# A change to a kernel

A Trainium2 kernel in Tile for eight cores. Each change is traced through the code before it is run; then its result is given, and at the end why.

## The inputs

From the reference program:

~~~python
D_MODEL = 2048
BATCH = 1
SEQ = 256
DEPTH = 1
CHUNK = 64
Q_BLOCK = 128
N_BRANCH = 3
D_RNN = D_MODEL // 2
N_RNN_BLOCKS = 8
RNN_BLOCK = D_RNN // N_RNN_BLOCKS
CONV_WIDTH = 4
LRU_C = 8.0
N_HEADS = 8
HEAD_DIM = 128
D_ATTN = N_HEADS * HEAD_DIM
D_POOL = D_MODEL // 2
POOL_WINDOWS = (2, 4, 8, 16)
N_POOL_GROUPS = 4
POOL_GROUP = D_POOL // N_POOL_GROUPS
D_FF = ((-(-8 * D_MODEL // 3) + 255) // 256) * 256
NORM_EPS = 1e-6
IN_SIZES = (D_RNN, D_RNN, D_ATTN, D_ATTN, D_ATTN, N_HEADS, D_POOL, N_BRANCH * D_MODEL)
D_IN = D_RNN * 2 + D_ATTN * 3 + N_HEADS + D_POOL + N_BRANCH * D_MODEL
kernel_name = "hybrid_rglru_fox_pool_block"
_drawn_inputs = setup_float32
def setup_float32(seed: int = 0) -> dict:
    key = jax.random.key(0)
    ks = jax.random.split(key, 24)
    f32 = jnp.float32
    nrm = lambda k, shape, s: jax.random.normal(k, shape, f32) * s
    a8 = jax.random.uniform(ks[10], (DEPTH, D_RNN), f32, 0.9, 0.999)
    a = a8 ** (1.0 / LRU_C)
    lru_lambda = jnp.log(a) - jnp.log1p(-a)
    return {
        "x": jax.random.normal(ks[0], (BATCH, SEQ, D_MODEL), f32),
        "g_mix": 1.0 + nrm(ks[1], (DEPTH, D_MODEL), 0.05),
        "w_in": nrm(ks[2], (DEPTH, D_MODEL, D_IN), D_MODEL ** -0.5),
        "b_forget": jax.random.uniform(ks[3], (DEPTH, N_HEADS), f32, 1.0, 4.0),
        "conv_w": nrm(ks[4], (DEPTH, CONV_WIDTH, D_RNN), CONV_WIDTH ** -0.5),
        "conv_b": nrm(ks[5], (DEPTH, D_RNN), 0.02),
        "w_rg": nrm(ks[6], (DEPTH, N_RNN_BLOCKS, RNN_BLOCK, RNN_BLOCK), RNN_BLOCK ** -0.5),
        "b_rg": nrm(ks[7], (DEPTH, D_RNN), 0.02),
        "w_ig": nrm(ks[8], (DEPTH, N_RNN_BLOCKS, RNN_BLOCK, RNN_BLOCK), RNN_BLOCK ** -0.5),
        "b_ig": nrm(ks[9], (DEPTH, D_RNN), 0.02),
        "lru_lambda": lru_lambda,
        "w_pool": nrm(ks[11], (DEPTH, N_POOL_GROUPS, POOL_GROUP, POOL_GROUP), POOL_GROUP ** -0.5),
        "pool_scale": 1.0 + nrm(ks[12], (DEPTH, D_POOL), 0.1),
        "w_branch_rnn": nrm(ks[13], (DEPTH, D_RNN, D_MODEL), D_RNN ** -0.5),
        "w_branch_attn": nrm(ks[14], (DEPTH, D_ATTN, D_MODEL), D_ATTN ** -0.5),
        "w_branch_pool": nrm(ks[15], (DEPTH, D_POOL, D_MODEL), D_POOL ** -0.5),
        "w_out": nrm(ks[16], (DEPTH, D_MODEL, D_MODEL), D_MODEL ** -0.5),
        "g_ffn": 1.0 + nrm(ks[17], (DEPTH, D_MODEL), 0.05),
        "w_ffn_in": nrm(ks[18], (DEPTH, D_MODEL, 2 * D_FF), D_MODEL ** -0.5),
        "w_ffn_out": nrm(ks[19], (DEPTH, D_FF, D_MODEL), D_FF ** -0.5),
        "g_final": 1.0 + nrm(ks[20], (D_MODEL,), 0.05),
    }
def setup_float32(seed=0):
    import zlib
    import numpy as np
    out = dict(_drawn_inputs(seed))
    spreads = {}
    factors = {'b_rg': 63.911, 'b_ig': 40.289}
    for name, (base, spread) in spreads.items():
        noise = np.random.default_rng([zlib.crc32(name.encode()), seed]).standard_normal(out[name].shape)
        drawn = base * np.exp(spread * noise) if base else spread * noise
        out[name] = __import__('jax').numpy.asarray(drawn.astype(out[name].dtype))
    for name, factor in factors.items():
        out[name] = (out[name] * factor).astype(out[name].dtype)
    return out
def setup_inputs():
    return {k: jnp.asarray(v).astype(jnp.bfloat16) for k, v in setup_float32(0).items()}
~~~

## The kernel

This version passes the check below. Parts that the changes do not touch are left out, as marked.

~~~python
import concourse.bass as bass
from concourse import mybir
BF = mybir.dt.bfloat16
F32 = mybir.dt.float32
ALU = mybir.AluOpType
AF = mybir.ActivationFunctionType
AX = mybir.AxisListType
ENG = mybir.EngineType
CORES = ("core_a", "core_b", "hbm")
D, S, FF = 2048, 256, 5632
FPC = FF // 8
# ... lines 12 to 19 stand in the diff
        "conv_w": (None, None, CORES),
        "conv_b": (None, CORES),
        "w_rg": (None, CORES, None, None),
        "b_rg": (None, CORES),
        "w_ig": (None, CORES, None, None),
        "b_ig": (None, CORES),
        "lru_lambda": (None, CORES),
        "w_pool": (None, ("core_a", "core_b"), None, "hbm"),
        "pool_scale": (None, CORES),
        "w_branch_rnn": (None, None, CORES),
        "w_branch_attn": (None, None, CORES),
        "w_branch_pool": (None, None, CORES),
        "w_out": (None, None, CORES),
        "g_ffn": (None, CORES),
        "w_ffn_out": (None, CORES, None),
    }
def kernel(tc, ins, outs):
    nc = tc.nc
    out = outs[0]
    pid_sp = nc.sync.partition_id()
    pid_dve = nc.vector.partition_id()
# ... lines 41 to 47 stand in the diff
            return ps.tile(shape, dt, name=name, tag="mm")
        def PQ(shape, name, dt=F32):
# ... lines 50 to 73 stand in the diff
            big.append(i)
        x = ins["x"][0].rearrange("(h p) d -> p h d", p=128)
# ... lines 76 to 137 stand in the diff
        maskn = st([128, 128], BF, "maskn")
        nc.gpsimd.memset(maskn[:], 0.0)
        nc.gpsimd.affine_select(out=maskn[:], in_=maskn[:], pattern=[[-1, 128]], compare_op=ALU.is_ge,
                                fill=-1e30, base=0, channel_multiplier=1)
        tmt = st([128, 256], F32, "tmt")
        nc.gpsimd.iota(tmt[:], pattern=[[1, 256]], base=0, channel_multiplier=-1, allow_small_or_imprecise_dtypes=True)
        tp1 = st([128, 256], F32, "tp1")
        nc.gpsimd.iota(tp1[:], pattern=[[1, 256]], base=1, channel_multiplier=0, allow_small_or_imprecise_dtypes=True)
        sp1 = st([128, 1], F32, "sp1")
        nc.gpsimd.iota(sp1[:], pattern=[[1, 1]], base=1, channel_multiplier=1, allow_small_or_imprecise_dtypes=True)
        wtab = st([128, 8], F32, "wtab")
        for g, w in enumerate((2.0, 4.0, 8.0, 16.0)):
            nc.gpsimd.memset(wtab[:, 2 * g:2 * g + 2], w)
        wsel = st([128, 1], F32, "wsel")
        nc.vector.tensor_copy(wsel[:], wtab[:, bass.ds(pid_dve, 1)])
        nwsel = st([128, 1], F32, "nwsel")
        nc.vector.tensor_scalar(out=nwsel[:], in0=wsel[:], scalar1=-1.0, scalar2=None, op0=ALU.mult)
# ... lines 155 to 159 left out
        nc.vector.scalar_tensor_tensor(out=band[:], in0=tmt[:], scalar=wsel[:], in1=band[:], op0=ALU.is_lt, op1=ALU.mult)
# ... lines 161 to 167 left out
        nc.vector.scalar_tensor_tensor(out=B1[:], in0=ident[:], scalar=nwsel[:], in1=band[:, 0:128],
                                       op0=ALU.mult, op1=ALU.add)
        vp = PQ([128, NROW], "vp", BF)
        nc.tensor.transpose(vp[:], vec[:], identb[0:NROW, 0:NROW])
        cst = st([128, NROW], F32, "cst")
        nc.vector.tensor_copy(cst[:], vp[:])
        def cc1(i):
            return cst[:, i:i + 1]
# ... lines 176 to 178 left out
        nc.scalar.activation(tn(0), cc1(R_LAM), AF.Abs)
        nc.scalar.activation(tn(1), tn(0), AF.Exp, scale=-1.0)
        nc.vector.tensor_scalar(out=tn(2), in0=tn(1), scalar1=1.0, scalar2=None, op0=ALU.add)
        nc.scalar.activation(tn(3), tn(2), AF.Ln)
        nc.vector.tensor_scalar(out=tn(4), in0=tn(2), scalar1=-1.0, scalar2=None, op0=ALU.add)
        nc.vector.tensor_scalar(out=tn(5), in0=tn(4), scalar1=0.0, scalar2=None, op0=ALU.is_equal)
        nc.vector.tensor_tensor(out=tn(4), in0=tn(4), in1=tn(5), op=ALU.add)
        nc.vector.reciprocal(tn(4), tn(4))
        nc.vector.scalar_tensor_tensor(out=tn(3), in0=tn(3), scalar=tn(4), in1=tn(5), op0=ALU.mult, op1=ALU.add)
        nc.vector.tensor_tensor(out=tn(3), in0=tn(3), in1=tn(1), op=ALU.mult)
        nc.vector.tensor_scalar(out=tn(6), in0=cc1(R_LAM), scalar1=0.0, scalar2=None, op0=ALU.min)
        nc.vector.tensor_tensor(out=tn(6), in0=tn(6), in1=tn(3), op=ALU.subtract)
        nc.vector.tensor_scalar(out=tn(7), in0=tn(6), scalar1=4.0, scalar2=None, op0=ALU.mult)
        nc.vector.tensor_scalar(out=tn(8), in0=tn(6), scalar1=-2.0, scalar2=None, op0=ALU.mult)
# ... lines 193 to 240 stand in the diff
        nc.scalar.copy(rx[:, 3:], p_rx[:])
        u = st([128, S], F32, "u")
        nc.vector.tensor_scalar(out=u[:], in0=rx[:, 0:S], scalar1=cc1(R_CW), scalar2=cc1(R_CB), op0=ALU.mult, op1=ALU.add)
        for k in range(1, 4):
            nc.vector.scalar_tensor_tensor(out=u[:], in0=rx[:, k:k + S], scalar=cc1(R_CW + k), in1=u[:],
                                           op0=ALU.mult, op1=ALU.add)
        ub = st([128, S], BF, "ub")
        nc.vector.tensor_copy(ub[:], u[:])
        p_ry = proj(w_ry, 0, "p_ry")
        p_ri = PQ([128, 2, S], "p_ri")
        nc.tensor.matmul(p_ri[:, 0, :], wrg[:], ub[:], start=True, stop=True)
        nc.tensor.matmul(p_ri[:, 1, :], wig[:], ub[:], start=True, stop=True)
        tr = st([128, S], F32, "tr", "tmt")
        ti = st([128, S], F32, "ti", "tp1")
        nc.scalar.activation(tr[:], p_ri[:, 0, :], AF.Tanh, bias=hbr, scale=0.5)
        nc.scalar.activation(ti[:], p_ri[:, 1, :], AF.Tanh, bias=hbi, scale=0.5)
        aa = st([128, S], F32, "aa", "band")
        nc.scalar.activation(aa[:], tr[:], AF.Exp, bias=ls4, scale=ls4)
        th = st([128, S], F32, "th")
        nc.scalar.activation(th[:], tr[:], AF.Tanh, bias=lsm2, scale=lsm2)
        iu = st([128, S], F32, "iu")
        nc.vector.scalar_tensor_tensor(out=iu[:], in0=ti[:], scalar=1.0, in1=u[:], op0=ALU.add, op1=ALU.mult)
        nc.vector.tensor_scalar(out=th[:], in0=th[:], scalar1=2.0 ** -60, scalar2=None, op0=ALU.max)
        ry = st([128, S], F32, "ry")
        nc.scalar.copy(ry[:], p_ry[:])
        g1 = st([128, S], F32, "g1")
        nc.gpsimd.tensor_tensor(out=g1[:], in0=ry[:], in1=ry[:], op=ALU.mult)
        nc.gpsimd.tensor_scalar(out=g1[:], in0=g1[:], scalar1=0.044715, scalar2=1.0, op0=ALU.mult, op1=ALU.add)
# ... lines 269 to 274 stand in the diff
        nc.scalar.activation(l0[:], th[:], AF.Ln)
        nc.vector.scalar_tensor_tensor(out=l0[:], in0=l0[:], scalar=0.5, in1=l1[:], op0=ALU.mult, op1=ALU.subtract)
        nc.scalar.activation(l0[:], l0[:], AF.Exp)
# ... lines 278 to 296 stand in the diff
        nc.vector.tensor_scalar(out=fl[:], in0=p_f[:], scalar1=bf32[:], scalar2=None, op0=ALU.add)
        fa = st([128, 2], F32, "fa")
        nc.scalar.activation(fa[:], fl[:], AF.Abs)
        nc.scalar.activation(fa[:], fa[:], AF.Exp, scale=-1.0)
        nc.scalar.activation(fa[:], fa[:], AF.Ln, bias=1.0)
        nc.vector.tensor_scalar(out=fl[:], in0=fl[:], scalar1=-1.0, scalar2=0.0, op0=ALU.mult, op1=ALU.max)
        nc.vector.tensor_tensor(out=fl[:], in0=fl[:], in1=fa[:], op=ALU.add)
        nls = st([128, 2, 128], F32, "nls")
        for h in range(2):
# ... lines 306 to 316 stand in the diff
        for h in range(2):
            nk = h + 1
            sc = PQ([128, nk, 128], f"sc{h}")
            for kb in range(nk):
                nc.tensor.matmul(sc[:, kb, :], qT[:, h * 128:(h + 1) * 128], kT[:, kb * 128:(kb + 1) * 128], start=True, stop=False)
                for j in range(kb):
                    nc.tensor.matmul(sc[:, kb, :], nls[:, j, :], ones[:], start=False, stop=False)
                nc.tensor.matmul(sc[:, kb, :], nls[:, kb, :], tri[:], start=False, stop=(kb != h))
                if kb == h:
                    nc.tensor.matmul(sc[:, kb, :], identb[:], maskn[:], start=False, stop=True)
            nc.vector.tensor_reduce(out=mx[:, h:h + 1], in_=sc[:], axis=AX.XY, op=ALU.max, negate=True)
            pr = prob[:, h:h + nk, :]
# ... lines 329 to 496 stand in the diff
~~~

## The check

Each version is built for the chip and then run in the instruction-level simulator with its race detector on. The run must end, and the outputs must be finite and agree with the reference within bounds. A version can fail by a data race, a semaphore race, a deadlock, NaN or inf, wrong values, a read of memory that it has not written, or a refusal by the build. The simulator fills memory that was never written with NaN and refuses most reads of bytes that still belong to an earlier tile. Tile gives a tile its slot at its first write; tiles of one tag take their slots in the order in which the code first writes them, while other ready work may be reordered; a deadlock over slots is found when the kernel is built.

## Change 1, to the kernel above

~~~diff
--- before.py
+++ after.py
@@ -12,8 +12,8 @@
 KB = D // 128
 EPS = 1e-6
 OFF_RX, OFF_RY, OFF_Q, OFF_K, OFF_V, OFF_F, OFF_P, OFF_G = 0, 1024, 2048, 3072, 4096, 5120, 5128, 6152
-R_GMIX, R_CW, R_CB, R_BR, R_BI, R_LAM, R_PS, R_GF = 0, 16, 20, 21, 22, 23, 24, 25
-NROW = 27
+R_CW, R_CB, R_BR, R_BI, R_LAM, R_PS, R_GF = 0, 4, 5, 6, 7, 8, 9
+NROW = 11
 def input_shard_spec():
     return {
         "b_forget": (None, CORES),
@@ -41,7 +41,7 @@
     from contextlib import ExitStack
     with ExitStack() as es:
         sb = es.enter_context(tc.sbuf_pool(name="sb", bufs=1))
-        wk = es.enter_context(tc.sbuf_pool(name="wk", bufs=3))
+        wk = es.enter_context(tc.sbuf_pool(name="wk", bufs=2))
         ps = es.enter_context(tc.psum_pool(name="ps", bufs=5))
         pq = es.enter_context(tc.psum_pool(name="pq", bufs=3))
         def PS(shape, name, dt=F32):
@@ -50,24 +50,30 @@
             return pq.tile(shape, dt, name=name, tag="sm")
         def st(shape, dt, name, tag=None):
             return sb.tile(shape, dt, name=name, tag=tag or name)
+        es.enter_context(tc.manual_schedule(engines={ENG.PE}))
+        G4 = [(0, 64), (64, 64), (128, 64), (192, 64)]
+        GI = [(0, 64), (64, 64), (128, 128)]
+        GO = [(0, 128), (128, 64), (192, 64)]
         ysrc = [st([128, S], BF, f"ysrc{b}") for b in range(3)]
         yall = [st([128, 8, S], BF, f"yall{b}") for b in range(3)]
-        msrc = [st([128, 2, 128], BF, f"msrc{h}") for h in range(2)]
-        mall = [st([128, 8, 2, 128], BF, f"mall{h}") for h in range(2)]
-        XW = 129
-        xsrc = [st([128, XW], F32, f"xsrc{h}") for h in range(2)]
-        xall = [st([128, 8, XW], F32, f"xall{h}") for h in range(2)]
-        rsrc = st([128, 8, 2, 2, 16], BF, "rsrc")
-        rall = st([128, 8, 2, 2, 16], BF, "rall")
-        pall = [st([128, 8, 16, 16], BF, f"pall{h}") for h in range(2)]
-        fsrc = [st([128, 256], BF, f"fsrc{h}") for h in range(2)]
-        fall = [st([128, 8, 256], BF, f"fall{h}") for h in range(2)]
-        shared = yall + mall + xall + [rall] + pall + fall
-        xt = st([128, 2, D], BF, "xt", "xt")
+        msrc = [st([128, 2, n], BF, f"msrc{i}") for i, (t0, n) in enumerate(G4)]
+        mall = [st([128, 8, 2, n], BF, f"mall{i}") for i, (t0, n) in enumerate(G4)]
+        xsrc = [st([128, n + 1], F32, f"xsrc{i}") for i, (t0, n) in enumerate(G4)]
+        xall = [st([128, 8, n + 1], F32, f"xall{i}") for i, (t0, n) in enumerate(G4)]
+        rsrc = [st([128, 8, 2, n // 8], BF, f"rsrc{i}") for i, (t0, n) in enumerate(GO)]
+        rall = [st([128, 8, 2, n // 8], BF, f"rall{i}") for i, (t0, n) in enumerate(GO)]
+        pall = [st([128, 8, 16, n // 8], BF, f"pall{i}") for i, (t0, n) in enumerate(GO)]
+        fsrc = [st([n, 256], BF, f"fsrc{i}") for i, (t0, n) in enumerate(GO)]
+        fall = [st([n, 8, 256], BF, f"fall{i}") for i, (t0, n) in enumerate(GO)]
+        shared = yall + mall + xall + rall + pall + fall
+        xh = st([128, 2, 2, D], BF, "xh", "a1")
+        xt, hn = xh[:, 0], xh[:, 1]
         big = []
-        def load(t, src):
+        def load(t, src, pace=True):
             i = nc.sync.dma_start(out=t, in_=src)
-            if len(big) >= 7:
+            if not pace:
+                return
+            if len(big) >= 8:
                 tc.add_manual_dep(i.ins, big[-3].ins.name,
                                   mybir.DependencyInfo(mybir.DependencyClass.Sync, mybir.DependencyReason.DATA),
                                   reason="pace")
@@ -76,62 +82,101 @@
         for h in range(2):
             load(xt[:, h, :], x[:, h, :])
         w_in = ins["w_in"][0].rearrange("(k p) c -> p k c", p=128)
-        vec = st([NROW, 128], BF, "vec")
-        small = nc.gpsimd
-        small.dma_start(out=vec[R_GMIX:R_GMIX + 16, :], in_=ins["g_mix"][0].rearrange("(k p) -> k p", p=128))
-        small.dma_start(out=vec[R_CW:R_CW + 4, :], in_=ins["conv_w"][0])
-        for r, n in ((R_CB, "conv_b"), (R_BR, "b_rg"), (R_BI, "b_ig"), (R_LAM, "lru_lambda"), (R_PS, "pool_scale")):
-            small.dma_start(out=vec[r:r + 1, :], in_=ins[n][:])
-        small.dma_start(out=vec[R_GF:R_GF + 2, :], in_=ins["g_ffn"][0].rearrange("(k p) -> k p", p=128))
-        bfg = st([128, 1], BF, "bfg")
-        small.dma_start(out=bfg[:], in_=ins["b_forget"][0].partition_broadcast(128))
-        gfin = st([128, 256], BF, "gfin")
-        gf2 = ins["g_final"][:].rearrange("(k f) -> k f", k=8)
-        for k in range(8):
-            small.dma_start(out=gfin[k * 16:(k + 1) * 16, :], in_=gf2[k].partition_broadcast(16))
-        def w_cols(name, off, width, stride):
-            t = st([128, KB, width], BF, name)
+        gmv = st([16, 128], BF, "gmv")
+        nc.scalar.dma_start(out=gmv[:], in_=ins["g_mix"][0].rearrange("(k p) -> k p", p=128))
+        def w_cols(name, off, width, stride, t=None):
+            if t is None:
+                t = st([128, KB, width], BF, name)
             load(t[:], w_in[:, :, bass.ds(pid_sp * stride + off, width)])
             return t
         w_rx = w_cols("w_rx", OFF_RX, 128, 128)
+        vec = st([NROW, 128], BF, "vec")
+        load(vec[R_CW:R_CW + 4, :], ins["conv_w"][0], False)
+        for r, n in ((R_CB, "conv_b"), (R_BR, "b_rg"), (R_BI, "b_ig"), (R_LAM, "lru_lambda"), (R_PS, "pool_scale")):
+            load(vec[r:r + 1, :], ins[n][:], False)
+        load(vec[R_GF:R_GF + 2, :], ins["g_ffn"][0].rearrange("(k p) -> k p", p=128), False)
         wrg = st([128, 128], BF, "wrg")
         wig = st([128, 128], BF, "wig")
-        load(wrg[:], ins["w_rg"][0, 0])
-        load(wig[:], ins["w_ig"][0, 0])
+        load(wrg[:], ins["w_rg"][0, 0], False)
+        load(wig[:], ins["w_ig"][0, 0], False)
         w_ry = w_cols("w_ry", OFF_RY, 128, 128)
+        w_g = st([128, 3, KB, 256], BF, "w_g", "a2")
+        w_cols("", OFF_G, 256, 256, w_g[:, 0])
         w_k = w_cols("w_k", OFF_K, 128, 128)
         w_q = w_cols("w_q", OFF_Q, 128, 128)
         w_f = st([128, KB, 1], BF, "w_f")
-        load(w_f[:], w_in[:, :, bass.ds(pid_sp + OFF_F, 1)])
+        load(w_f[:], w_in[:, :, bass.ds(pid_sp + OFF_F, 1)], False)
+        bfg = st([128, 1], BF, "bfg")
+        load(bfg[:], ins["b_forget"][0].partition_broadcast(128), False)
         w_v = w_cols("w_v", OFF_V, 128, 128)
+        w_cols("", OFF_G + D, 256, 256, w_g[:, 1])
         w_p = st([128, KB, 256], BF, "w_p")
         load(w_p[:], w_in[:, :, bass.ds((pid_sp // 2) * 256 + OFF_P, 256)])
         w_pl = st([128, 2, 128], BF, "w_pl")
-        load(w_pl[:], ins["w_pool"][0, 0].rearrange("(k p) c -> p k c", p=128))
-        w_g = [w_cols(f"w_g{b}", OFF_G + b * D, 256, 256) for b in range(3)]
+        load(w_pl[:], ins["w_pool"][0, 0].rearrange("(k p) c -> p k c", p=128), False)
+        w_cols("", OFF_G + 2 * D, 256, 256, w_g[:, 2])
         wb = []
-        for n in ("w_branch_rnn", "w_branch_pool", "w_branch_attn"):
+        for n in ("w_branch_rnn", "w_branch_attn", "w_branch_pool"):
             t = st([128, 8, 256], BF, n)
             load(t[:], ins[n][0].rearrange("(k p) c -> p k c", p=128))
             wb.append(t)
         wo = st([128, KB, 256], BF, "wo")
-        load(wo[:], ins["w_out"][0].rearrange("(k p) c -> p k c", p=128))
+        wov = ins["w_out"][0].rearrange("(k p) c -> p k c", p=128)
+        for k in range(0, KB, 8):
+            load(wo[:, k:k + 8, :], wov[:, k:k + 8, :])
         xo = st([128, 2, 256], BF, "xo")
-        load(xo[:], x[:, :, bass.ds(pid_sp * 256, 256)])
-        w_fi = ins["w_ffn_in"][0].rearrange("(k p) c -> p k c", p=128)
+        load(xo[:], x[:, :, bass.ds(pid_sp * 256, 256)], False)
+        gfin = {}
+        def load_gfin(n):
+            t8 = n // 8
+            t = st([8 * t8, 256], BF, f"gfin{n}")
+            gf2 = ins["g_final"][:].rearrange("(k f) -> k f", k=8)
+            for k in range(8):
+                nc.gpsimd.dma_start(out=t[k * t8:(k + 1) * t8, :], in_=gf2[k].partition_broadcast(t8))
+            gfin[n] = t
+        onesq = st([128, 128], BF, "onesq")
+        nc.gpsimd.memset(onesq[:], 1.0)
+        onesb = onesq[:, 0:1]
+        identb = st([128, 128], BF, "identb")
+        nc.gpsimd.affine_select(out=identb[:], in_=onesq[:], pattern=[[-1, 128]], compare_op=ALU.is_equal,
+                                fill=0.0, base=0, channel_multiplier=1)
+        neghalf = st([128, 2], F32, "neghalf")
+        nc.gpsimd.memset(neghalf[:], -0.5)
         ones = st([128, 128], F32, "ones")
         nc.gpsimd.memset(ones[:], 1.0)
-        onesb = st([128, 1], BF, "onesb")
-        nc.gpsimd.memset(onesb[:], 1.0)
         ident = st([128, 128], F32, "ident")
         nc.gpsimd.affine_select(out=ident[:], in_=ones[:], pattern=[[-1, 128]], compare_op=ALU.is_equal,
                                 fill=0.0, base=0, channel_multiplier=1)
-        identb = st([128, 128], BF, "identb")
-        nc.vector.tensor_copy(identb[:], ident[:])
-        onesq = st([128, 128], BF, "onesq")
-        nc.gpsimd.memset(onesq[:], 1.0)
-        m16 = st([128, 16], F32, "m16")
-        nc.vector.tensor_reduce(out=m16[:], in_=ident[:].rearrange("p (k t) -> p t k", t=16), axis=AX.X, op=ALU.add)
+        vp = PQ([128, 16], "vp", BF)
+        nc.tensor.transpose(vp[:], gmv[:], identb[0:16, 0:16])
+        gmx = st([128, 16], F32, "gmx")
+        nc.vector.tensor_copy(gmx[:], vp[:])
+        ss = st([128, 4], F32, "ss")
+        junk = st([128, D], BF, "junk")
+        HD = D // 2
+        for h in range(2):
+            nc.scalar.activation(junk[:, 0:HD], xt[:, h, 0:HD], AF.Square, accum_out=ss[:, h:h + 1])
+            nc.vector.scalar_tensor_tensor(out=junk[:, HD:D], in0=xt[:, h, HD:D], scalar=1.0, in1=xt[:, h, HD:D],
+                                           op0=ALU.mult, op1=ALU.mult, accum_out=ss[:, 2 + h:3 + h])
+            nc.vector.tensor_tensor(out=ss[:, h:h + 1], in0=ss[:, h:h + 1], in1=ss[:, 2 + h:3 + h], op=ALU.add)
+            nc.vector.tensor_scalar(out=ss[:, h:h + 1], in0=ss[:, h:h + 1], scalar1=1.0 / D, scalar2=EPS,
+                                    op0=ALU.mult, op1=ALU.add)
+            nc.gpsimd.tensor_tensor(out=ss[:, h:h + 1], in0=ss[:, h:h + 1], in1=neghalf[:, 0:1], op=ALU.pow)
+            nc.vector.tensor_scalar(out=hn[:, h, :], in0=xt[:, h, :], scalar1=ss[:, h:h + 1], scalar2=None, op0=ALU.mult)
+        hT = st([128, KB, S], BF, "hT")
+        for q4 in range(4):
+            pt = PS([128, 4, S], "pt", BF)
+            for h in range(2):
+                for kk in range(4):
+                    k = q4 * 4 + kk
+                    nc.tensor.transpose(pt[:, kk, h * 128:(h + 1) * 128], hn[:, h, k * 128:(k + 1) * 128], identb[:])
+            if q4 % 2 == 0:
+                nc.vector.tensor_tensor(out=hT[:, q4 * 4:q4 * 4 + 4, :], in0=pt[:],
+                                        in1=gmx[:, q4 * 4:q4 * 4 + 4].unsqueeze(2).to_broadcast([128, 4, S]), op=ALU.mult)
+            else:
+                for kk in range(4):
+                    k = q4 * 4 + kk
+                    nc.scalar.activation(hT[:, k, :], pt[:, kk, :], AF.Copy, scale=gmx[:, k:k + 1])
         tri = st([128, 128], F32, "tri")
         nc.gpsimd.affine_select(out=tri[:], in_=ones[:], pattern=[[1, 128]], compare_op=ALU.is_ge,
                                 fill=0.0, base=0, channel_multiplier=-1)
@@ -193,48 +238,29 @@
         nc.vector.tensor_scalar(out=tn(9), in0=cc1(R_BR), scalar1=0.5, scalar2=None, op0=ALU.mult)
         nc.vector.tensor_scalar(out=tn(10), in0=cc1(R_BI), scalar1=0.5, scalar2=None, op0=ALU.mult)
         ls4, lsm2, hbr, hbi = tn(7), tn(8), tn(9), tn(10)
-        hn = st([128, 2, D], BF, "hn")
-        ss = st([128, 2], F32, "ss")
-        junk = st([128, D], BF, "junk")
-        epsd = st([128, 1], F32, "epsd")
-        nc.gpsimd.memset(epsd[:], EPS)
-        neghalf = st([128, 1], F32, "neghalf")
-        nc.gpsimd.memset(neghalf[:], -0.5)
-        for h in range(2):
-            nc.scalar.activation(junk[:], xt[:, h, :], AF.Square, accum_out=ss[:, h:h + 1])
-            nc.vector.tensor_scalar(out=ss[:, h:h + 1], in0=ss[:, h:h + 1], scalar1=1.0 / D, scalar2=EPS,
-                                    op0=ALU.mult, op1=ALU.add)
-            nc.gpsimd.tensor_tensor(out=ss[:, h:h + 1], in0=ss[:, h:h + 1], in1=neghalf[:], op=ALU.pow)
-            nc.vector.tensor_scalar(out=hn[:, h, :], in0=xt[:, h, :], scalar1=ss[:, h:h + 1], scalar2=None, op0=ALU.mult)
-        hT = st([128, KB, S], BF, "hT")
-        for q4 in range(4):
-            pt = PS([128, 4, S], "pt", BF)
-            for kk in range(4):
-                for h in range(2):
-                    k = q4 * 4 + kk
-                    nc.tensor.transpose(pt[:, kk, h * 128:(h + 1) * 128], hn[:, h, k * 128:(k + 1) * 128], identb[:])
-            if q4 % 2 == 0:
-                nc.vector.tensor_tensor(out=hT[:, q4 * 4:q4 * 4 + 4, :], in0=pt[:],
-                                        in1=cst[:, q4 * 4:q4 * 4 + 4].unsqueeze(2).to_broadcast([128, 4, S]), op=ALU.mult)
-            else:
-                for kk in range(4):
-                    k = q4 * 4 + kk
-                    nc.scalar.activation(hT[:, k, :], pt[:, kk, :], AF.Copy, scale=cc1(k))
         def proj(w, a, name):
             p = PS([128, S], name)
             for k in range(KB):
                 nc.tensor.matmul(p[:], w[:, k, a:a + 128], hT[:, k, :], start=(k == 0), stop=(k == KB - 1))
             return p
-        cc = es.enter_context(tc.collective(replica_groups=[list(range(8))], shared_outs=[t[:] for t in shared], sems=14))
-        semi = iter(range(14))
+        NSEM = 3 + 4 + 4 + 1 + 3 + 3 + 2
+        cc = es.enter_context(tc.collective(replica_groups=[list(range(8))], shared_outs=[t[:] for t in shared], sems=NSEM))
+        semi = iter(range(NSEM))
         def gather(dst, src, pat="R p f -> S p R f"):
             s = cc.sems[next(semi)]
-            n = cc.remote_dma_broadcast_einops(dst, src, remote_sem=s, repeat=pat)
+            cc.remote_dma_broadcast_einops(dst, src, remote_sem=s, repeat=pat)
             cc.wait_inc(s, 16, acquire=[dst])
-        def a2a(dst, src, pat):
+        def a2a(dst, src, pat="R p S f -> S p R f"):
             s = cc.sems[next(semi)]
             cc.remote_dma_broadcast_einops(dst, src, remote_sem=s, rearrange=pat)
             cc.wait_inc(s, 16, acquire=[dst])
+        gt = st([128, 2, 3, S], BF, "gt")
+        def gate(b, j):
+            p_g = proj(w_g[:, b], j * 128, "p_g")
+            nc.scalar.activation(gt[:, j, b, :], p_g[:], AF.Tanh, scale=0.5)
+        def tokmajor(w, width, p, h, ks):
+            for k in ks:
+                nc.tensor.matmul(p, hT[:, k, h * 128:(h + 1) * 128], w[:, k, 0:width], start=(k == 0), stop=(k == KB - 1))
         p_rx = proj(w_rx, 0, "p_rx")
         rx = st([128, 3 + S], F32, "rx")
         nc.vector.memset(rx[:, 0:3], 0.0)
@@ -269,6 +295,8 @@
         nc.gpsimd.tensor_tensor(out=g1[:], in0=g1[:], in1=ry[:], op=ALU.mult)
         nc.scalar.activation(g1[:], g1[:], AF.Tanh, scale=0.7978845608028654)
         nc.vector.scalar_tensor_tensor(out=g1[:], in0=g1[:], scalar=1.0, in1=ry[:], op0=ALU.add, op1=ALU.mult)
+        gate(0, 0)
+        gate(0, 1)
         l1 = st([128, S], F32, "l1")
         nc.scalar.activation(l1[:], th[:], AF.Ln, bias=1.0)
         l0 = st([128, S], F32, "l0")
@@ -278,19 +306,17 @@
         nc.vector.tensor_tensor(out=iu[:], in0=iu[:], in1=l0[:], op=ALU.mult)
         hh = st([128, S], F32, "hh")
         nc.vector.tensor_tensor_scan(hh[:], aa[:], iu[:], 0.0, ALU.mult, ALU.add)
-        nc.vector.scalar_tensor_tensor(out=ysrc[0][:], in0=g1[:], scalar=0.5, in1=hh[:], op0=ALU.mult, op1=ALU.mult)
+        nc.vector.scalar_tensor_tensor(out=ysrc[0][:], in0=g1[:], scalar=0.25, in1=hh[:], op0=ALU.mult, op1=ALU.mult)
         gather(yall[0][:], ysrc[0][:])
         p_k = proj(w_k, 0, "p_k")
         kT = st([128, S], BF, "kT")
-        nc.scalar.copy(kT[:], p_k[:])
+        nc.vector.tensor_copy(kT[:], p_k[:])
         p_q = proj(w_q, 0, "p_q")
         qT = st([128, S], BF, "qT")
-        nc.scalar.mul(qT[:], p_q[:], 128.0 ** -0.5)
+        nc.vector.tensor_scalar(out=qT[:], in0=p_q[:], scalar1=128.0 ** -0.5, scalar2=None, op0=ALU.mult)
         p_f = PQ([128, 2], "p_f")
         for h in range(2):
-            for k in range(KB):
-                nc.tensor.matmul(p_f[:, h:h + 1], hT[:, k, h * 128:(h + 1) * 128], w_f[:, k, :],
-                                 start=(k == 0), stop=(k == KB - 1))
+            tokmajor(w_f, 1, p_f[:, h:h + 1], h, range(KB))
         bf32 = st([128, 1], F32, "bf32")
         nc.vector.tensor_copy(bf32[:], bfg[:])
         fl = st([128, 2], F32, "fl")
@@ -306,11 +332,10 @@
             nc.vector.tensor_scalar(out=nls[:, h, :], in0=ones[:], scalar1=fl[:, h:h + 1], scalar2=None, op0=ALU.mult)
         p_v = PS([128, 2, 128], "p_v")
         for h in range(2):
-            for k in range(KB):
-                nc.tensor.matmul(p_v[:, h, :], hT[:, k, h * 128:(h + 1) * 128], w_v[:, k, :],
-                                 start=(k == 0), stop=(k == KB - 1))
+            tokmajor(w_v, 128, p_v[:, h, :], h, range(KB))
         vt = st([128, 2, 128], BF, "vt")
-        nc.scalar.copy(vt[:], p_v[:])
+        nc.vector.tensor_copy(vt[:], p_v[:])
+        gate(1, 0)
         prob = st([128, 3, 128], BF, "prob")
         mx = st([128, 2], F32, "mx")
         rs = st([128, 2], F32, "rs")
@@ -329,168 +354,228 @@
             nc.scalar.activation(pr, sc[:], AF.Exp, bias=mx[:, h:h + 1], accum_out=rs[:, h:h + 1])
             nc.vector.reciprocal(rs[:, h:h + 1], rs[:, h:h + 1])
             nc.vector.tensor_scalar(out=pr, in0=pr, scalar1=rs[:, h:h + 1], scalar2=None, op0=ALU.mult)
-        ptp = PQ([128, 3, 128], "ptp", BF)
-        for i in range(3):
-            nc.tensor.transpose(ptp[:, i, :], prob[:, i, :], identb[:])
-        pT = st([128, 3, 128], BF, "pT")
-        nc.vector.tensor_copy(pT[:], ptp[:])
+        gate(1, 1)
+        p_ps = []
+        for h in range(2):
+            p_p = PS([128, 256], "p_p")
+            tokmajor(w_p, 256, p_p[:], h, range(KB))
+            p_ps.append(p_p)
+            if h == 0:
+                ptp = PQ([128, 3, 128], "ptp", BF)
+                for i in range(3):
+                    nc.tensor.transpose(ptp[:, i, :], prob[:, i, :], identb[:])
+                pT = st([128, 3, 128], BF, "pT")
+                nc.vector.tensor_copy(pT[:], ptp[:])
         p_o = PQ([128, S], "p_o")
         nc.tensor.matmul(p_o[:, 0:128], vt[:, 0, :], pT[:, 0, :], start=True, stop=True)
         nc.tensor.matmul(p_o[:, 128:256], vt[:, 0, :], pT[:, 1, :], start=True, stop=False)
         nc.tensor.matmul(p_o[:, 128:256], vt[:, 1, :], pT[:, 2, :], start=False, stop=True)
-        nc.vector.tensor_copy(ysrc[2][:], p_o[:])
-        gather(yall[2][:], ysrc[2][:])
+        nc.vector.tensor_scalar(out=ysrc[1][:], in0=p_o[:], scalar1=0.5, scalar2=None, op0=ALU.mult)
+        gather(yall[1][:], ysrc[1][:])
         ut = st([128, 2, 256], BF, "ut")
         for h in range(2):
-            p_p = PS([128, 256], "p_p")
-            for k in range(KB):
-                nc.tensor.matmul(p_p[:], hT[:, k, h * 128:(h + 1) * 128], w_p[:, k, :], start=(k == 0), stop=(k == KB - 1))
-            nc.scalar.copy(ut[:, h, :], p_p[:])
+            nc.scalar.copy(ut[:, h, :], p_ps[h][:])
+        gate(2, 0)
         pooled = st([128, 2, S], BF, "pooled")
         for c in range(2):
             pw = PQ([128, S], "pw")
             nc.tensor.matmul(pw[:], ut[:, 0, c * 128:(c + 1) * 128], B0[:], start=True, stop=False)
             nc.tensor.matmul(pw[:, 128:256], ut[:, 1, c * 128:(c + 1) * 128], B1[:], start=False, stop=True)
             nc.vector.tensor_tensor(out=pooled[:, c, :], in0=pw[:], in1=icnt[:], op=ALU.mult)
+        p_g = PS([128, S], "p_g")
+        for k in range(8):
+            nc.tensor.matmul(p_g[:], w_g[:, 2, k, 128:256], hT[:, k, :], start=(k == 0), stop=False)
         p_yc = PQ([128, S], "p_yc")
         for c in range(2):
             nc.tensor.matmul(p_yc[:], w_pl[:, c, :], pooled[:, c, :], start=(c == 0), stop=(c == 1))
-        nc.vector.tensor_scalar(out=ysrc[1][:], in0=p_yc[:], scalar1=cc1(R_PS), scalar2=None, op0=ALU.mult)
-        gather(yall[1][:], ysrc[1][:])
-        gt = st([128, 2, 3, S], BF, "gt")
-        for bi, b in enumerate((0, 2, 1)):
-            for j in range(2):
-                p_g = proj(w_g[b], j * 128, "p_g")
-                nc.scalar.activation(gt[:, j, bi, :], p_g[:], AF.Tanh, scale=0.5)
-        wfi = []
-        for i, (a, b) in enumerate(((0, 256), (256, 512), (512, 704))):
-            tags = (("w_g0", "w_p"), ("w_g1", "w_g2"), ("xt", "hn"))[i]
-            pair = []
-            for gu in range(2):
-                t = st([128, KB, b - a], BF, f"wfi{i}{gu}", tags[gu])
-                load(t[:], w_fi[:, :, bass.ds(pid_sp * FPC + gu * FF + a, b - a)])
-                pair.append(t)
-            wfi.append(pair)
-        for h in range(2):
-            t0, t1 = h * 128, (h + 1) * 128
-            for j in range(2):
-                pb = PS([128, 3, 128], "pb")
-                for bi in range(3):
+        nc.vector.tensor_scalar(out=ysrc[2][:], in0=p_yc[:], scalar1=cc1(R_PS), scalar2=0.5, op0=ALU.mult, op1=ALU.mult)
+        gather(yall[2][:], ysrc[2][:])
+        for k in range(8, KB):
+            nc.tensor.matmul(p_g[:], w_g[:, 2, k, 128:256], hT[:, k, :], start=False, stop=(k == KB - 1))
+        nc.scalar.activation(gt[:, 1, 2, :], p_g[:], AF.Tanh, scale=0.5)
+        w_fi = ins["w_ffn_in"][0].rearrange("(k p) (g c) -> p k g c", p=128, g=2)
+        wA = st([128, KB, 2, 256], BF, "wA", "a1")
+        wB = st([128, KB, 2, 448], BF, "wB", "a2")
+        for wt_, a, n in ((wA, 0, 256), (wB, 256, 448)):
+            for k in range(0, KB, 4):
+                for gu in range(2):
+                    load(wt_[:, k:k + 4, gu, :], w_fi[:, k:k + 4, gu, bass.ds(pid_sp * FPC + a, n)])
+        for i, (t0, n) in enumerate(G4):
+            pb = PS([128, 2, 3, n], "pb")
+            for b in range(3):
+                for j in range(2):
                     for k in range(8):
-                        nc.tensor.matmul(pb[:, bi, :], wb[bi][:, k, j * 128:(j + 1) * 128], yall[bi][:, k, t0:t1],
+                        nc.tensor.matmul(pb[:, j, b, :], wb[b][:, k, j * 128:(j + 1) * 128], yall[b][:, k, t0:t0 + n],
                                          start=(k == 0), stop=(k == 7))
-                m3 = wk.tile([128, 3, 128], F32, name="m3")
-                nc.vector.scalar_tensor_tensor(out=m3[:], in0=gt[:, j, :, t0:t1], scalar=1.0, in1=pb[:], op0=ALU.add, op1=ALU.mult)
-                nc.vector.tensor_tensor(out=m3[:, 0, :], in0=m3[:, 0, :], in1=m3[:, 1, :], op=ALU.add)
-                nc.vector.tensor_tensor(out=m3[:, 0, :], in0=m3[:, 0, :], in1=m3[:, 2, :], op=ALU.add)
-                nc.scalar.mul(msrc[h][:, j, :], m3[:, 0, :], 0.5)
-            gather(mall[h][:], msrc[h][:], "R p j f -> S p R j f")
+            m3 = wk.tile([128, 2, 3, n], F32, name="m3")
+            nc.vector.scalar_tensor_tensor(out=m3[:].rearrange("p j b t -> p (j b) t"),
+                                           in0=gt[:, :, :, t0:t0 + n].rearrange("p j b t -> p (j b) t"), scalar=1.0,
+                                           in1=pb[:].rearrange("p j b t -> p (j b) t"), op0=ALU.add, op1=ALU.mult)
+            nc.vector.tensor_tensor(out=m3[:, :, 0, :], in0=m3[:, :, 0, :], in1=m3[:, :, 1, :], op=ALU.add)
+            nc.vector.tensor_tensor(out=msrc[i][:], in0=m3[:, :, 0, :], in1=m3[:, :, 2, :], op=ALU.add)
+            gather(mall[i][:], msrc[i][:], "R p j f -> S p R j f")
         wfo = []
         for k, tg in enumerate(("w_rx", "w_ry", "w_k", "w_q", "w_v", "w_branch_attn")):
             t = st([128, D], BF, f"wfo{k}", tg)
             if k < 5:
                 load(t[:], ins["w_ffn_out"][0, k * 128:(k + 1) * 128, :])
             else:
+                nc.gpsimd.memset(t[0:64, :], 0.0)
                 load(t[64:128, :], ins["w_ffn_out"][0, 640:704, :])
             wfo.append(t)
-        for h in range(2):
-            t0, t1 = h * 128, (h + 1) * 128
-            px = PS([128, 2, 128], "px")
+        for i, (t0, n) in enumerate(G4):
+            nc.gpsimd.memset(xsrc[i][:, n:n + 1], 0.0)
+        for i, (t0, n) in enumerate(G4):
+            px = PS([128, 2, n], "px")
+            h, o = t0 // 128, t0 % 128
             for j in range(2):
+                nc.tensor.matmul(px[:, j, :], xo[:, h, j * 128:(j + 1) * 128], identb[:, o:o + n], start=True, stop=False)
                 for k in range(KB):
-                    nc.tensor.matmul(px[:, j, :], wo[:, k, j * 128:(j + 1) * 128], mall[h][:, k // 2, k % 2, :],
-                                     start=(k == 0), stop=False)
-                nc.tensor.matmul(px[:, j, :], xo[:, h, j * 128:(j + 1) * 128], identb[:], start=False, stop=True)
-            sq = wk.tile([128, 2, 128], BF, name="sq")
+                    nc.tensor.matmul(px[:, j, :], wo[:, k, j * 128:(j + 1) * 128], mall[i][:, k // 2, k % 2, :],
+                                     start=False, stop=(k == KB - 1))
+            sq = wk.tile([128, 2, n], BF, name="sq")
             nc.scalar.activation(sq[:], px[:], AF.Square)
             for j in range(2):
-                nc.vector.tensor_scalar(out=xsrc[h][:, j * 64:(j + 1) * 64].bitcast(BF), in0=px[:, j, :], scalar1=cc1(R_GF + j),
-                                        scalar2=None, op0=ALU.mult)
+                nc.vector.tensor_scalar(out=xsrc[i][:, j * n // 2:(j + 1) * n // 2].bitcast(BF), in0=px[:, j, :],
+                                        scalar1=cc1(R_GF + j), scalar2=None, op0=ALU.mult)
             p_s = PQ([128, 1], "p_s")
             for j in range(2):
-                nc.tensor.matmul(p_s[:], sq[:, j, :], onesb[:], start=(j == 0), stop=(j == 1))
-            nc.vector.tensor_copy(xsrc[h][:, 128:129], p_s[:])
-            gather(xall[h][:], xsrc[h][:])
-            for j in range(2):
-                nc.vector.tensor_copy(rsrc[:, :, h, j, :], px[:, j, :].rearrange("p (s t) -> p s t", s=8))
-        a2a(rall[:].rearrange("p r h j t -> p r (h j t)"), rsrc[:].rearrange("p s h j t -> p s (h j t)"), "R p S f -> S p R f")
-        wt = st([128, KB, 128], BF, "wt", "w_branch_pool")
-        nc.gpsimd.tensor_copy(wt[:, :, 0:64], wfi[2][0][:, :, 128:192])
-        nc.gpsimd.tensor_copy(wt[:, :, 64:128], wfi[2][1][:, :, 128:192])
-        act = [st([128, 6, 128], BF, f"act{h}") for h in range(2)]
-        for h in range(2):
-            r2 = wk.tile([128, 1], F32, name="r2")
-            nc.vector.tensor_reduce(out=r2[:], in_=xall[h][:, :, 128:129], axis=AX.XY, op=ALU.add)
-            nc.vector.tensor_scalar(out=r2[:], in0=r2[:], scalar1=1.0 / D, scalar2=EPS, op0=ALU.mult, op1=ALU.add)
-            nc.gpsimd.tensor_tensor(out=r2[:], in0=r2[:], in1=neghalf[:], op=ALU.pow)
-            dg = wk.tile([128, 128], F32, name="dg")
-            nc.vector.tensor_scalar(out=dg[:], in0=ident[:], scalar1=r2[:], scalar2=None, op0=ALU.mult)
-            p_r = PQ([128, 128], "p_r")
-            nc.tensor.matmul(p_r[:], ones[:], dg[:], start=True, stop=True)
-            rbc = wk.tile([128, 128], F32, name="rbc")
-            nc.vector.tensor_copy(rbc[:], p_r[:])
-            def xk(k):
-                return xall[h][:, k // 2, (k % 2) * 64:(k % 2 + 1) * 64].bitcast(BF)
-            for j in range(5):
-                pf = PS([128, 2, 128], "pf")
+                nc.tensor.matmul(p_s[0:n, :], sq[:, j, :], onesb, start=(j == 0), stop=(j == 1))
+            nc.vector.tensor_copy(xsrc[i][0:n, n:n + 1], p_s[0:n, :])
+            gather(xall[i][:], xsrc[i][:])
+            for gi, (s0, m) in enumerate(GO):
+                if s0 <= t0 < s0 + m:
+                    c0 = (t0 - s0) // (m // 8)
+                    c1 = c0 + n // (m // 8)
+                    nc.vector.tensor_copy(rsrc[gi][:, c0:c1, :, :].rearrange("p s j t -> p j s t"),
+                                          px[:].rearrange("p j (s t) -> p j s t", t=m // 8))
+                    if s0 + m == t0 + n:
+                        a2a(rall[gi][:].rearrange("p r j t -> p r (j t)"), rsrc[gi][:].rearrange("p s j t -> p s (j t)"))
+        wt = st([128, KB, 2, 64], BF, "wt", "w_branch_pool")
+        nc.gpsimd.tensor_copy(wt[:], wB[:, :, :, 384:448])
+        act = st([128, 6, S], BF, "act", "w_p")
+        nc.gpsimd.memset(act[0:64, 5, :], 0.0)
+        xdg = {}
+        for gi, (t0, n) in enumerate(GI):
+            parts = [(i, s0 - t0, m) for i, (s0, m) in enumerate(G4) if t0 <= s0 < t0 + n]
+            rbc = wk.tile([128, n], F32, name=f"rbc{n}")
+            p_r = PQ([128, n], "p_r")
+            for i, o, m in parts:
+                r2 = wk.tile([128, 1], F32, name="r2")
+                nc.vector.tensor_reduce(out=r2[0:m, :], in_=xall[i][0:m, :, m:m + 1], axis=AX.XY, op=ALU.add)
+                nc.vector.tensor_scalar(out=r2[0:m, :], in0=r2[0:m, :], scalar1=1.0 / D, scalar2=EPS, op0=ALU.mult, op1=ALU.add)
+                nc.gpsimd.tensor_tensor(out=r2[0:m, :], in0=r2[0:m, :], in1=neghalf[0:m, 0:1], op=ALU.pow)
+                dg = wk.tile([128, m], F32, name="dg")
+                nc.vector.tensor_scalar(out=dg[0:m, :], in0=ident[0:m, 0:m], scalar1=r2[0:m, :], scalar2=None, op0=ALU.mult)
+                xdg[(gi, i)] = dg
+            def xk(i, m, k):
+                return xall[i][:, k // 2, (k % 2) * (m // 2):(k % 2 + 1) * (m // 2)].bitcast(BF)
+            def rbcast():
+                for i, o, m in parts:
+                    nc.tensor.matmul(p_r[:, o:o + m], ones[0:m, :], xdg[(gi, i)][0:m, :], start=True, stop=True)
+                nc.vector.tensor_copy(rbc[:], p_r[:])
+            def finish(pf, j):
+                zt = wk.tile([128, 2, n], F32, name=f"zt{n}")
+                nc.vector.tensor_tensor(out=zt[:], in0=pf, in1=rbc[:].unsqueeze(1).to_broadcast([128, 2, n]), op=ALU.mult)
+                sg = wk.tile([128, n], F32, name=f"sg{n}")
+                nc.scalar.activation(sg[:], zt[:, 0, :], AF.Silu)
+                nc.vector.tensor_tensor(out=act[:, j, t0:t0 + n], in0=sg[:], in1=zt[:, 1, :], op=ALU.mult)
+            def finish2(pf2, j):
+                zt = wk.tile([128, 2, n], F32, name=f"zt{n}")
                 for gu in range(2):
-                    w = wfi[j // 2][gu]
-                    for k in range(KB):
-                        nc.tensor.matmul(pf[:, gu, :], w[:, k, (j % 2) * 128:(j % 2 + 1) * 128], xk(k), start=(k == 0), stop=(k == KB - 1))
-                zt = wk.tile([128, 2, 128], F32, name="zt")
-                nc.vector.tensor_tensor(out=zt[:], in0=pf[:], in1=rbc[:].unsqueeze(1).to_broadcast([128, 2, 128]), op=ALU.mult)
-                sg = wk.tile([128, 128], F32, name="sg")
+                    nc.vector.tensor_tensor(out=zt[:, gu, :], in0=pf2[gu][:], in1=rbc[:], op=ALU.mult)
+                sg = wk.tile([128, n], F32, name=f"sg{n}")
                 nc.scalar.activation(sg[:], zt[:, 0, :], AF.Silu)
-                nc.vector.tensor_tensor(out=act[h][:, j, :], in0=sg[:], in1=zt[:, 1, :], op=ALU.mult)
-            pf = PS([128, 128], "pf")
-            for k in range(KB):
-                nc.tensor.matmul(pf[:], wt[:, k, :], xk(k), start=(k == 0), stop=(k == KB - 1))
-            zt = wk.tile([128, 128], F32, name="ztt")
+                nc.vector.tensor_tensor(out=act[:, j, t0:t0 + n], in0=sg[:], in1=zt[:, 1, :], op=ALU.mult)
+            if gi == 0:
+                pfs = [[PS([128, n], "pfk") for gu in range(2)] for j in range(2)]
+                for kq in range(0, KB, 4):
+                    for j in range(2):
+                        for gu in range(2):
+                            for k in range(kq, kq + 4):
+                                nc.tensor.matmul(pfs[j][gu][:], wA[:, k, gu, j * 128:(j + 1) * 128], xk(0, n, k),
+                                                 start=(k == 0), stop=(k == KB - 1))
+                rbcast()
+                for j in range(2):
+                    finish2(pfs[j], j)
+            for j in range(2 if gi == 0 else 0, 5):
+                pf = PS([128, 2, n], "pf")
+                w, jj = (wA, j) if j < 2 else (wB, j - 2)
+                for gu in range(2):
+                    for i, o, m in parts:
+                        for k in range(KB):
+                            nc.tensor.matmul(pf[:, gu, o:o + m], w[:, k, gu, jj * 128:(jj + 1) * 128], xk(i, m, k),
+                                             start=(k == 0), stop=(k == KB - 1))
+                if j == 0:
+                    rbcast()
+                finish(pf[:], j)
+            pf = PS([128, n], "pf")
+            for i, o, m in parts:
+                for k in range(KB):
+                    nc.tensor.matmul(pf[:, o:o + m], wt[:, k].rearrange("p g c -> p (g c)"), xk(i, m, k),
+                                     start=(k == 0), stop=(k == KB - 1))
+            zt = wk.tile([128, n], F32, name=f"ztt{n}")
             nc.vector.tensor_tensor(out=zt[:], in0=pf[:], in1=rbc[:], op=ALU.mult)
-            sg = wk.tile([128, 128], F32, name="sgt")
+            sg = wk.tile([128, n], F32, name=f"sgt{n}")
             nc.scalar.activation(sg[64:128, :], zt[0:64, :], AF.Silu)
-            nc.vector.tensor_tensor(out=act[h][64:128, 5, :], in0=sg[64:128, :], in1=zt[64:128, :], op=ALU.mult)
-        psrc = [st([128, 8, 16, 16], BF, f"psrc{h}", ("junk", "w_branch_rnn")[h]) for h in range(2)]
-        for h in range(2):
-            for c4 in range(4):
-                po = PS([128, 4, 128], "po")
-                for ci in range(4):
-                    c = c4 * 4 + ci
-                    for k in range(5):
-                        nc.tensor.matmul(po[:, ci, :], wfo[k][:, c * 128:(c + 1) * 128], act[h][:, k, :], start=(k == 0), stop=False)
-                    nc.tensor.matmul(po[:, ci, :], wfo[5][64:128, c * 128:(c + 1) * 128], act[h][64:128, 5, :], start=False, stop=True)
-                dst = psrc[h][:, :, c4 * 4:c4 * 4 + 4, :].rearrange("p s c t -> p c s t")
-                src = po[:].rearrange("p c (s t) -> p c s t", s=8)
-                if c4 % 2 == 0:
-                    nc.vector.tensor_copy(dst, src)
-                else:
-                    nc.scalar.copy(dst, src)
-            a2a(pall[h][:].rearrange("p r k t -> p r (k t)"), psrc[h][:].rearrange("p s k t -> p s (k t)"), "R p S f -> S p R f")
-        for h in range(2):
-            py = PQ([128, 16, 16], "py")
+            nc.vector.tensor_tensor(out=act[64:128, 5, t0:t0 + n], in0=sg[64:128, :], in1=zt[64:128, :], op=ALU.mult)
+        load_gfin(128)
+        load_gfin(64)
+        m16 = {}
+        for n in (128, 64):
+            m16[n] = st([n, n // 8], F32, f"m16_{n}")
+            nc.vector.tensor_reduce(out=m16[n][:], in_=ident[0:n, 0:n].rearrange("p (k t) -> p t k", t=n // 8), axis=AX.X, op=ALU.add)
+        psrc = [st([128, 8, 16, n // 8], BF, f"psrc{i}", ("junk", "w_branch_rnn", "wo")[i]) for i, (t0, n) in enumerate(GO)]
+        def ffn_out(gi):
+            t0, n = GO[gi]
+            nb = 512 // n
+            for c4 in range(0, 16, nb):
+                po = PS([128, nb, n], "po")
+                for ci in range(nb):
+                    c = c4 + ci
+                    for k in range(6):
+                        nc.tensor.matmul(po[:, ci, :], wfo[k][:, c * 128:(c + 1) * 128], act[:, k, t0:t0 + n], start=(k == 0), stop=(k == 5))
+                for e, (c0, c1) in enumerate(((0, nb // 2), (nb // 2, nb))):
+                    dst = psrc[gi][:, :, c4 + c0:c4 + c1, :].rearrange("p s c t -> p c s t")
+                    src = po[:, c0:c1, :].rearrange("p c (s t) -> p c s t", s=8)
+                    if e == 0:
+                        nc.vector.tensor_copy(dst, src)
+                    else:
+                        nc.scalar.copy(dst, src)
+            a2a(pall[gi][:].rearrange("p r k t -> p r (k t)"), psrc[gi][:].rearrange("p s k t -> p s (k t)"))
+        def final(gi):
+            t0, n = GO[gi]
+            t8 = n // 8
+            py = PQ([128, 16, t8], "py")
+            nc.tensor.matmul(py[:], identb[:], rall[gi][:], start=True, stop=False)
             for r in range(8):
-                nc.tensor.matmul(py[:], identb[:], pall[h][:, r], start=(r == 0), stop=False)
-            nc.tensor.matmul(py[:], identb[:], rall[:, :, h], start=False, stop=True)
-            yt = wk.tile([128, 2, 8, 16], BF, name="yt")
+                nc.tensor.matmul(py[:], identb[:], pall[gi][:, r], start=False, stop=(r == 7))
+            yt = wk.tile([128, 2, 8, t8], BF, name=f"yt{n}")
             pyv = py[:].rearrange("p (k a) t -> p a k t", a=2)
             nc.vector.tensor_copy(yt[:], pyv)
-            y2 = wk.tile([128, 2, 8, 16], BF, name="y2")
+            y2 = wk.tile([128, 2, 8, t8], BF, name=f"y2{n}")
             nc.scalar.activation(y2[:], pyv, AF.Square)
-            p_n = PQ([128, 16], "p_n")
+            pz = PQ([n, 2, 128], "pz", BF)
+            for a in range(2):
+                nc.tensor.transpose(pz[:, a, :], yt[:, a].rearrange("p k t -> p (k t)"), identb[:])
+            p_n = PQ([128, t8], "p_n")
             for k in range(16):
                 nc.tensor.matmul(p_n[:], onesq[:], y2[:, k // 8, k % 8, :], start=(k == 0), stop=(k == 15))
             rn = wk.tile([128, 1], F32, name="rn")
             rj = wk.tile([128, 16], F32, name="rj")
-            nc.vector.scalar_tensor_tensor(out=rj[:], in0=p_n[:], scalar=1.0 / D, in1=m16[:], op0=ALU.mult, op1=ALU.mult,
-                                           accum_out=rn[:])
-            nc.vector.tensor_scalar(out=rn[:], in0=rn[:], scalar1=EPS, scalar2=None, op0=ALU.add)
-            nc.gpsimd.tensor_tensor(out=rn[:], in0=rn[:], in1=neghalf[:], op=ALU.pow)
-            pz = PQ([128, 2, 128], "pz", BF)
-            for a in range(2):
-                nc.tensor.transpose(pz[:, a, :], yt[:, a].rearrange("p k t -> p (k t)"), identb[:])
-            nc.vector.scalar_tensor_tensor(out=fsrc[h][:], in0=pz[:].rearrange("p a f -> p (a f)"), scalar=rn[:], in1=gfin[:],
-                                           op0=ALU.mult, op1=ALU.mult)
-            gather(fall[h][:], fsrc[h][:])
-            ov = out[0, h * 128:(h + 1) * 128, :].rearrange("(r t) (k f) -> k t r f", r=8, k=8)
+            nc.vector.scalar_tensor_tensor(out=rj[0:n, 0:t8], in0=p_n[0:n, :], scalar=1.0 / D, in1=m16[n][:], op0=ALU.mult,
+                                           op1=ALU.mult, accum_out=rn[0:n, :])
+            nc.vector.tensor_scalar(out=rn[0:n, :], in0=rn[0:n, :], scalar1=EPS, scalar2=None, op0=ALU.add)
+            nc.gpsimd.tensor_tensor(out=rn[0:n, :], in0=rn[0:n, :], in1=neghalf[0:n, 0:1], op=ALU.pow)
+            nc.vector.scalar_tensor_tensor(out=fsrc[gi][:], in0=pz[:].rearrange("p a f -> p (a f)"), scalar=rn[0:n, :],
+                                           in1=gfin[n][:], op0=ALU.mult, op1=ALU.mult)
+            gather(fall[gi][:], fsrc[gi][:])
+            ov = out[0, t0:t0 + n, :].rearrange("(r t) (k f) -> k t r f", r=8, k=8)
             for k in range(8):
-                nc.sync.dma_start(out=ov[k], in_=fall[h][k * 16:(k + 1) * 16])
+                (nc.sync if k % 2 == 0 else nc.scalar).dma_start(out=ov[k], in_=fall[gi][k * t8:(k + 1) * t8])
+        ffn_out(0)
+        ffn_out(1)
+        final(0)
+        ffn_out(2)
+        final(1)
+        final(2)
~~~

### Trace

1. Diff in order.
- Constants: `R_GMIX` goes, `NROW` becomes 11.
- `wk` gets two buffers. PE gets a manual schedule. Token groups are G4 (4x64), GI (64, 64, 128) and GO (128, 64, 64).
- `xt` and `hn` become halves of `xh`, tag a1. Gate weights become one `w_g`, tag a2. Loads are reordered, some unpaced.
- Identities, norm and `hT` move up, with `gmx` for the norm gain.
- Semaphores become `NSEM`. Gates are interleaved. Branch order is rnn, attn, pool, with the halves folded into `ysrc`.
- `wA` and `wB` take a1 and a2. `act` takes w_p, `psrc[2]` takes wo.
- FFN, output and final stages run per group.

2. Row constants. `R_CW`=0 covers rows 0-3, then 4, 5, 6, 7, 8, and `R_GF`=9 covers 9-10. That is 11 rows, each with a `load`. The second `vp` is [128,11] bf16. The Trainium skill's PSUM page says an odd-length transpose zeroes the half-word after its last element; that falls in the padded bank and nothing reads it. `gmx` comes from `gmv`, 16 rows, through `identb[0:16, 0:16]`, written by the earlier `affine_select`. Old `cc1(k)` readers now use `gmx[:, k:k + 1]`.

3. Names moved up. `identb` is written from `onesq`, itself memset just before. `neghalf`, `ones` and `ident` precede `tri`, `ss` and the later users. `onesb` is now a [128,1] access pattern used without `[:]`. `epsd` had no reader among the printed lines.

4. Norm. ACT fills `junk[:, 0:HD]` and `ss[:, h]`; DVE fills the other half and `ss[:, 2 + h]`, in fp32. Their sum is taken before the scale by 1/D and the pow. All 2048 columns are counted once.

5. Semaphore count: `3 + 4 + 4 + 1 + 3 + 3 + 2` = 20. Calls: yall 3, mall 4, xall 4, rall 3, pall 3, fall 3 = 20. The iterator ends exactly, and each semaphore serves one transfer, so no two transfers share one.

6. Are the shared receive buffers ever another tile's slot? yall, mall, xall, rall, pall and fall each have their own tag, so a peer's early write cannot land on a live tile.

7. Space, in bytes per partition.
- Exchange buffers: 1536+12288+1024+8192+1152+8320+1024+1024+8192+1536+12288 = 56576.
- a1 16384 and a2 max(24576, 28672) = 28672: 101632.
- gmv 256, five column weights 20480, vec 256, wrg and wig 512, w_f and bfg 64: 123200.
- w_p 8192, w_pl 512, branches 12288, wo 8192, xo 1024, gfin 1024: 154432.
- Identities, ones, gmx, ss, junk, hT: 13952, giving 168384.
- tri to nwsel 2944, cst 64, gt 3072: 174464.
- RNN 9760, attention and pooling tiles 6304, m16 96: 190624.
- `wk`: 8320 per buffer, twice: 207264.

Against about 208 KiB (about 212,800) this leaves about 5,550. The declarations of `band`, B0, B1, `icnt` and the `tn` tile are left out. At 256-column shapes they come to roughly 2.9 KB. Measured as a difference, the change adds 6496 in `sb` and removes 3712 in `wk`, a net 2784. It appears to fit, with a residual doubt over the unseen lines.

8. PSUM. 5+3 banks. `pb` is 2*3*64*4 = 1536 bytes; `po` is 512 fp32 in both shapes; `pt` is 2 KiB. Does a `start=True` clear an open group? In `px`, j=0 finishes before j=1 starts. In `pb`, `pf` and `p_r` each column group closes before the next. `pfs` does interleave groups, but its four are separate PS tiles and so separate banks. `p_g` stays open across `p_yc`, in another pool's bank. None is cleared.

9. Can PE order deadlock on slots? At gi=0, `pfs` takes four of five slots. `rbcast()` then uses PQ and the `finish2` calls free them; `pf` for j=2 has the fifth slot. In gi=1 and 2, `rbcast` follows j=0 and precedes its `finish`. `dg` has two buffers: gi=0 and 1 use one each, gi=2 needs both, each freed by the earlier `p_r` matmul. In `final`, `py`, `pz` and `p_n` fill three PQ slots; `py` leaves after `yt` and `y2`, which need nothing later.

10. Can slot reuse in SBUF cycle? `wA` waits for the last transposes of `hn`; `wB` for the last `p_g` matmul; wfo0-4 for projections; wfo5 and `wt` for `pb` i=3; `act` for `p_p`. All are earlier on PE, and none of those needs a later load. The pacing edge points only backward, to `big[-3]`.

11. Branch scales. Rnn 0.5*0.25 replaces 0.5*0.5 then 0.5; attention and pool carry 0.5. `ysrc[1]` is attention, its weight is `wb[1]`, its gate is `OFF_G + D`; pool is index 2 everywhere. The old `(0, 2, 1)` pairing gives the same association.

12. FFN indices. `wA` holds columns 0-255, `wB` 256-703; j=2..4 use `wB` 0-383, and `wt` takes 384-447 of both halves. Core 7 reads up to 7*704+704 = 5632, in bounds. Chunk 5 contracts 128 rows: `act[0:64, 5, :]` and `t[0:64, :]` are memset to zero, so no NaN enters.

13. Exchange x. With n=64, each j fills 32 fp32 words, and the square sum is at column 64. Rows 64-127 of that column are zeroed by `nc.gpsimd.memset(xsrc[i][:, n:n + 1], 0.0)`, so the whole sent tile is written. `xk` reads the same halves.

14. Residual: i=0 fills `rsrc[0]` slots 0-3 (t=16), i=1 slots 4-7 then sends; i=2 and i=3 fill 0-7 of their own tiles with t=8. `py` chunk 2r+j matches `rall`. `m16` selects p mod t8, agreeing with `pz` rows (k t), and `gfin[n]` rows match. The output view `(r t) (k f)` matches `fall` rows k*t8+t.

15. Shared PSUM reads by ACT and DVE (`px`, `po`) could collide, but Tile orders same-bank access by two engines. DVE operands keep one PSUM input each: `pz` with `gfin`, `p_n` with `m16`. GpSimd touches no PSUM; its copy to `wt` reads `wB` in SBUF.

16. Weighing: no fault followed through. The riskiest new access is the full-height contraction of chunk 5, closed by the two zero memsets. Remaining doubts are the about 5,550 bytes left for unseen tiles (H) and slot timing under the PE order (D). The forecast is that the version passes.

Verdict before the run: it passes the check (chance of passing: 77 in 100).

### Result

The version passed the check.

## Why change 1 passed

A near version read memory that it had not written, or went out of bounds:

~~~text
concourse.bass_interp.WorkerFailure: Worker process crashed during simulation: 2 (exit code 1), 5 (exit code 1), 7 (exit code 1), 8 (exit code 1)
Worker 2 raised RuntimeError: Attempt to read data for sbuf tensor xsrc0_126 (id: 20) accessed memory that's partially uninitialized
(The other workers' errors are in this exception's `raised`, and on stderr.)
~~~

From that version to this one:

~~~diff
--- before.py
+++ after.py
@@ -425,4 +425,6 @@
             wfo.append(t)
         for i, (t0, n) in enumerate(G4):
+            nc.gpsimd.memset(xsrc[i][:, n:n + 1], 0.0)
+        for i, (t0, n) in enumerate(G4):
             px = PS([128, 2, n], "px")
             h, o = t0 // 128, t0 % 128
@@ -479,15 +481,22 @@
                 nc.scalar.activation(sg[:], zt[:, 0, :], AF.Silu)
                 nc.vector.tensor_tensor(out=act[:, j, t0:t0 + n], in0=sg[:], in1=zt[:, 1, :], op=ALU.mult)
+            def finish2(pf2, j):
+                zt = wk.tile([128, 2, n], F32, name=f"zt{n}")
+                for gu in range(2):
+                    nc.vector.tensor_tensor(out=zt[:, gu, :], in0=pf2[gu][:], in1=rbc[:], op=ALU.mult)
+                sg = wk.tile([128, n], F32, name=f"sg{n}")
+                nc.scalar.activation(sg[:], zt[:, 0, :], AF.Silu)
+                nc.vector.tensor_tensor(out=act[:, j, t0:t0 + n], in0=sg[:], in1=zt[:, 1, :], op=ALU.mult)
             if gi == 0:
-                pfs = [PS([128, 2, n], "pf0"), PS([128, 2, n], "pf1")]
+                pfs = [[PS([128, n], "pfk") for gu in range(2)] for j in range(2)]
                 for kq in range(0, KB, 4):
                     for j in range(2):
                         for gu in range(2):
                             for k in range(kq, kq + 4):
-                                nc.tensor.matmul(pfs[j][:, gu, :], wA[:, k, gu, j * 128:(j + 1) * 128], xk(0, n, k),
+                                nc.tensor.matmul(pfs[j][gu][:], wA[:, k, gu, j * 128:(j + 1) * 128], xk(0, n, k),
                                                  start=(k == 0), stop=(k == KB - 1))
                 rbcast()
                 for j in range(2):
-                    finish(pfs[j][:], j)
+                    finish2(pfs[j], j)
             for j in range(2 if gi == 0 else 0, 5):
                 pf = PS([128, 2, n], "pf")
~~~

The place where the near version broke is the statistics column of the new 64-token groups. `p_s[0:n, :]` holds only n rows, and `nc.vector.tensor_copy(xsrc[i][0:n, n:n + 1], p_s[0:n, :])` therefore fills rows 0 to 63 of column 64. The two `tensor_scalar` writes fill columns 0 to 63 on all 128 partitions. `gather(xall[i][:], xsrc[i][:])` then sends the whole tile, so rows 64 to 127 of column 64 are read as well.

The line that keeps this right is `nc.gpsimd.memset(xsrc[i][:, n:n + 1], 0.0)`, run for all four groups before the `px` loop. Tile orders it before the copy, which overwrites rows 0 to 63 of the same column.

The near version lacks that memset, and worker 2 stops on `xsrc0`, "partially uninitialized". The message names the tensor but not the instruction; in the printed lines only the send reads `xsrc`. The other lines of that diff give each interleaved group of `pfs` its own tile, and so its own bank; that is a separate repair, which this message does not report.

The rule for this send, a read of unwritten bytes is refused, comes from the check and the message. `r2` reads only `xall[i][0:m, :, m:m + 1]`, so the missing rows would not have entered the result. In the old kernel n was 128 and the copy `xsrc[h][:, 128:129]` filled every row, so no memset was needed.

On a chip. No chip run of this version is shown, and a pass in the simulator leaves that open.

The trace in hindsight. The forecast was right. Step 13 decided it: it found the half-filled column and quoted the memset that completes the tile. Step 16 nevertheless named chunk 5 of `act` as the riskiest access, while the near run stopped at `xsrc0`.

Step 11 is false in "Rnn 0.5*0.25 replaces 0.5*0.5 then 0.5": the printed lines replace 0.5 in `ysrc[0]` and 0.5 in `msrc` by a single 0.25. The product stays 0.25, so its finding stands.

The sums of step 7 recount to 207264 and about 5,550, and its net growth to 2784. Its 2.9 KB for `band`, `B0`, `B1`, `icnt` and `tn` rested on left-out lines. The pass settles the doubts about space and about slot order under the manual PE schedule, for this build.

To carry over. When a change shrinks a token group below 128 but keeps a 128-partition tile that is sent whole, check that every row of each narrow column is written, even rows the receiver does not use.
